# A change to a kernel

A Trainium2 kernel in Tile for eight cores. Each change is traced through the code before it is run; then its result is given, and at the end why.

## The inputs

From the reference program:

~~~python
D_MODEL = 2048
BATCH = 1
SEQ = 256
DEPTH = 2
N_HEADS = 16
HEAD_DIM = 128
N_KV_HEADS = 4
Q_GROUP = N_HEADS // N_KV_HEADS
ATT_WIDTH = N_HEADS * HEAD_DIM
KV_WIDTH = N_KV_HEADS * HEAD_DIM
MOBA_BLOCK = 256
MOBA_TOPK = 3
Q_CHUNK = 128
SWA_WINDOW = 128
SWA_BLOCK = 128
NUM_BUCKETS = 32
MAX_DISTANCE = 128
D_FF = 5504
CONV_WIDTH = 3
N_A_LAYERS = DEPTH // 2
N_B_LAYERS = DEPTH - N_A_LAYERS
ALPHA = (2.0 * DEPTH) ** 0.25
BETA = (8.0 * DEPTH) ** -0.25
LN_EPS = 1e-5
NEG = -1e30
kernel_name = "yoco_moba_swa_convffn_deepnorm"
_drawn_inputs = setup_float32
def setup_float32(seed: int = 0) -> dict:
    key = jax.random.key(0)
    ks = jax.random.split(key, 16)
    f32 = jnp.float32
    nrm = lambda k, shape, s: jax.random.normal(k, shape, f32) * s
    x = nrm(ks[0], (BATCH, SEQ, D_MODEL), 1.0)
    rel_bias = nrm(ks[1], (NUM_BUCKETS, N_HEADS), 0.5)
    qkv_scale = jnp.concatenate([jnp.ones((2 * ATT_WIDTH,), f32), jnp.full((ATT_WIDTH,), BETA, f32)])
    moba_w_qkv = nrm(ks[2], (N_A_LAYERS, D_MODEL, 3 * ATT_WIDTH), D_MODEL ** -0.5) * qkv_scale
    moba_w_o = nrm(ks[3], (N_A_LAYERS, ATT_WIDTH, D_MODEL), BETA * ATT_WIDTH ** -0.5)
    kv_scale = jnp.concatenate([jnp.ones((KV_WIDTH,), f32), jnp.full((KV_WIDTH,), BETA, f32)])
    swa_w_kv = nrm(ks[4], (D_MODEL, 2 * KV_WIDTH), D_MODEL ** -0.5) * kv_scale
    swa_w_q = nrm(ks[5], (N_B_LAYERS, D_MODEL, ATT_WIDTH), D_MODEL ** -0.5)
    swa_sinks = nrm(ks[6], (N_B_LAYERS, N_HEADS), 1.0)
    swa_w_o = nrm(ks[7], (N_B_LAYERS, ATT_WIDTH, D_MODEL), BETA * ATT_WIDTH ** -0.5)
    ffn_w_up = nrm(ks[8], (DEPTH, D_MODEL, 2 * D_FF), D_MODEL ** -0.5)
    ffn_conv_w = nrm(ks[9], (DEPTH, CONV_WIDTH, 2 * D_FF), CONV_WIDTH ** -0.5)
    ffn_conv_b = nrm(ks[10], (DEPTH, 2 * D_FF), 0.01)
    ffn_w_down = nrm(ks[11], (DEPTH, D_FF, D_MODEL), BETA * D_FF ** -0.5)
    ln_g = 1.0 + nrm(ks[12], (DEPTH, 2, D_MODEL), 0.02)
    ln_b = nrm(ks[13], (DEPTH, 2, D_MODEL), 0.02)
    return {"x": x, "rel_bias": rel_bias, "moba_w_qkv": moba_w_qkv, "moba_w_o": moba_w_o,
            "swa_w_kv": swa_w_kv, "swa_w_q": swa_w_q, "swa_sinks": swa_sinks, "swa_w_o": swa_w_o,
            "ffn_w_up": ffn_w_up, "ffn_conv_w": ffn_conv_w, "ffn_conv_b": ffn_conv_b,
            "ffn_w_down": ffn_w_down, "ln_g": ln_g, "ln_b": ln_b}
def setup_float32(seed=0):
    import zlib
    import numpy as np
    out = dict(_drawn_inputs(seed))
    spreads = {}
    factors = {'swa_sinks': 25.728, 'ffn_conv_b': 8.0, 'rel_bias': 2.822, 'swa_w_q': 2.747}
    for name, (base, spread) in spreads.items():
        noise = np.random.default_rng([zlib.crc32(name.encode()), seed]).standard_normal(out[name].shape)
        drawn = base * np.exp(spread * noise) if base else spread * noise
        out[name] = __import__('jax').numpy.asarray(drawn.astype(out[name].dtype))
    for name, factor in factors.items():
        out[name] = (out[name] * factor).astype(out[name].dtype)
    return out
def setup_inputs():
    return {k: jnp.asarray(v).astype(jnp.bfloat16) for k, v in setup_float32(0).items()}
~~~

## The kernel

This version passes the check below.

~~~python
import math
import ml_dtypes
import numpy as np
import concourse.bass as bass
from concourse import mybir
BF = mybir.dt.bfloat16
F32 = mybir.dt.float32
ACT = mybir.ActivationFunctionType
ALU = mybir.AluOpType
AX = mybir.AxisListType
GROUPS = [list(range(8))]
ALL8 = ("core_a", "core_b", "hbm")
D = 2048
KT = 16
HD = 128
DFF = 5504
CH = 688
ALPHA = 4.0 ** 0.25
EPS = 1e-5
NEG = -1e30
SCALE = HD ** -0.5
NV = 384
def input_shard_spec():
    return {
        "rel_bias": (None, ALL8),
        "moba_w_o": (None, ALL8, None),
        "swa_w_q": (None, None, ALL8),
        "swa_sinks": (None, ALL8),
        "swa_w_o": (None, ALL8, None),
        "ffn_w_down": (None, ALL8, None),
    }
def _bucket(n):
    n = max(n, 0)
    if n < 16:
        return n
    big = 16 + int(np.float32(np.log(np.float32(n) / np.float32(16))) / np.float32(math.log(8.0)) * np.float32(16))
    return min(big, 31)
def _onehot():
    oh = np.zeros((33, 2, NV), np.float32)
    for i in range(NV):
        d = 255 - i
        oh[_bucket(d), :, i] = 1.0
        if d < 0:
            oh[32, :, i] = NEG
        if d >= 128:
            oh[32, 1, i] = NEG
    return oh.astype(ml_dtypes.bfloat16)
def kernel(tc, ins, outs):
    nc = tc.nc
    out = outs[0]
    V, S, T, G = nc.vector, nc.scalar, nc.tensor, nc.gpsimd
    ident_d = nc.inline_tensor(np.eye(128, dtype=np.float32).astype(ml_dtypes.bfloat16), name="ident_d")
    bind = np.zeros((128, 128), np.float32)
    for p in range(128):
        bind[p, p % 16::16] = 1.0 / D
    bind_d = nc.inline_tensor(bind, name="bind_d")
    oh_d = nc.inline_tensor(_onehot(), name="oh_d")
    skew_d = nc.dram_tensor("skew_d", [128, 4 * NV], BF, kind="Internal")
    with (
        tc.sbuf_pool(name="wt", bufs=1) as wt,
        tc.sbuf_pool(name="cst", bufs=1) as cst,
        tc.sbuf_pool(name="act", bufs=2) as sb,
        tc.psum_pool(name="ps", bufs=1) as ps,
    ):
        def up_ps(shape, name, dt=F32):
            return ps.tile(shape, dt, tag="up", bufs=3, name=name)
        def dn_ps(shape, name, dt=F32):
            return ps.tile(shape, dt, tag="dn", bufs=2, name=name)
        def at_ps(shape, name, dt=F32):
            return ps.tile(shape, dt, tag="att", bufs=3, name=name)
        pid = nc.sync.partition_id()
        chain = []
        late = []
        cum = [0.0]
        eta = {}
        def wload(o, i):
            ins_ = nc.sync.dma_start(out=o, in_=i)
            if len(chain) >= 4:
                tc.add_manual_dep(
                    ins_.ins, chain[-4].ins.name,
                    mybir.DependencyInfo(mybir.DependencyClass.Sync, mybir.DependencyReason.DATA),
                    reason="load pacing",
                )
            chain.append(ins_)
            n = 2
            for d_ in o.shape:
                n *= d_
            cum[0] += n / 0.32e6
            return 3.6 + cum[0]
        scr0 = wt.tile([128, KT, CH], BF, tag="ug1", name="scr0")[:].rearrange("p k f -> p (k f)")
        scr1 = wt.tile([128, KT, CH], BF, tag="uv1", name="scr1")[:].rearrange("p k f -> p (k f)")
        ident = cst.tile([128, 128], BF, name="ident")
        nc.scalar.dma_start(out=ident[:], in_=ident_d[:])
        oh = scr1[0:33, 3072:3072 + 2 * NV].rearrange("p (a n) -> p a n", a=2)
        nc.scalar.dma_start(out=oh, in_=oh_d[:])
        rb = cst.tile([33, 2], BF, name="rb")
        nc.scalar.dma_start(out=rb[0:32, :], in_=ins["rel_bias"][:, :])
        bindt = cst.tile([128, 128], F32, name="bindt")
        nc.scalar.dma_start(out=bindt[:], in_=bind_d[:])
        x = ins["x"]
        xtok = []
        xa = scr0[:, 0:D]
        eta["x0a"] = wload(xa[:, 0:1024], x[0, 0:128, 0:1024])
        eta["x0b"] = wload(xa[:, 1024:2048], x[0, 0:128, 1024:2048])
        xtok.append(xa)
        wqkv = ins["moba_w_qkv"][0].rearrange("(k p) f -> p k f", p=128)
        wq0 = wt.tile([128, KT, 256], BF, tag="wa", name="wq0")
        wk0 = wt.tile([128, KT, 256], BF, tag="wb", name="wk0")
        wv0 = wt.tile([128, KT, 256], BF, tag="wc", name="wv0")
        for nm, w_, base in (("q0", wq0, 0), ("k0", wk0, 2048), ("v0", wv0, 4096)):
            for k0 in (0, 8):
                eta[nm] = wload(w_[:, k0:k0 + 8, :], wqkv[:, k0:k0 + 8, bass.ds(pid * 256 + base, 256)])
        xb = scr0[:, D:2 * D]
        eta["x1"] = wload(xb, x[0, 128:256, :])
        xtok.append(xb)
        def load_wo(src, tag, name):
            w = wt.tile([128, 2, D], BF, tag=tag, name=name)
            for h in range(2):
                eta[name] = wload(w[:, h, :], src[0, h * 128:(h + 1) * 128, :])
            return w
        wo0 = load_wo(ins["moba_w_o"], "wo0", "wo0")
        hres = []
        for hf in range(2):
            r_ = cst.tile([128, 256], BF, name=f"xres{hf}")
            wload(r_[:], x[0, bass.ds(pid * 16 + hf * 128, 16), :].rearrange("t (c f) -> c t f", c=8))
            hres.append(r_)
        gb = cst.tile([128, 8, 256], BF, name="gb")
        for i in range(4):
            for j, nm in enumerate(("ln_g", "ln_b")):
                src = ins[nm][i // 2, i % 2]
                ap = bass.AP(src.tensor, src.offset, [[256, 8], [0, 16], [1, 256]])
                if i == 0:
                    wload(gb[:, 2 * i + j, :], ap)
                else:
                    late.append((gb[:, 2 * i + j, :], ap))
        for o_, i_ in late:
            nc.scalar.dma_start(out=o_, in_=i_)
        crow = scr1[0:8, 0:2 * CH].rearrange("p (a n) -> p a n", a=2)
        for l in range(2):
            nc.sync.dma_start(
                out=crow[3 * l:3 * l + 3, :, :],
                in_=ins["ffn_conv_w"][l].rearrange("j (g f) -> j g f", g=2)[:, :, bass.ds(pid * CH, CH)],
            )
        nc.sync.dma_start(
            out=crow[6:8, :, :],
            in_=ins["ffn_conv_b"].rearrange("l (g f) -> l g f", g=2)[:, :, bass.ds(pid * CH, CH)],
        )
        def load_up(l):
            g = wt.tile([128, KT, CH], BF, tag=f"ug{l}", name=f"upg{l}")
            v = wt.tile([128, KT, CH], BF, tag=f"uv{l}", name=f"upv{l}")
            src = ins["ffn_w_up"][l].rearrange("(k p) f -> p k f", p=128)
            for c0, cn, ks in ((0, 256, 8), (256, 432, 4)):
                for w_, base in ((g, 0), (v, DFF)):
                    for k0 in range(0, KT, ks):
                        eta[f"u{l}_{c0}"] = wload(w_[:, k0:k0 + ks, c0:c0 + cn], src[:, k0:k0 + ks, bass.ds(pid * CH + base + c0, cn)])
            return g, v, wt.tile([128, KT, 128], BF, tag="wr", name=f"rem{l}")
        def load_down(l):
            a = wt.tile([128, 4, D], BF, tag="ug0" if l else "dn0a", name=f"dna{l}")
            b = wt.tile([128, 2, D], BF, tag="uv0" if l else "wc", name=f"dnb{l}")
            src = ins["ffn_w_down"][l]
            for k in range(4):
                wload(a[:, k, :], src[k * 128:(k + 1) * 128, :])
            wload(b[0:112, 0, :], src[512:624, :])
            nc.gpsimd.memset(b[0:64, 1, :], 0.0)
            eta[f"d{l}"] = wload(b[64:128, 1, :], src[624:688, :])
            return a, b
        wup = [None, None]
        wdn = [None, None]
        wup[0] = load_up(0)
        wdn[0] = load_down(0)
        wq1 = wt.tile([128, KT, 256], BF, tag="wa", name="wq1")
        sq = ins["swa_w_q"][0].rearrange("(k p) f -> p k f", p=128)
        for k0 in (0, 8):
            eta["q1"] = wload(wq1[:, k0:k0 + 8, :], sq[:, k0:k0 + 8, :])
        wkv1 = wt.tile([128, 2, KT, HD], BF, tag="wb", name="wkv1")
        skv = ins["swa_w_kv"].rearrange("(k p) f -> p k f", p=128)
        kvh = pid // 2
        for j in range(2):
            eta["kv1"] = wload(wkv1[:, j, :, :], skv[:, :, bass.ds(kvh * HD + j * 512, HD)])
        wo1 = load_wo(ins["swa_w_o"], "wo0", "wo1")
        wup[1] = load_up(1)
        wdn[1] = load_down(1)
        sink = cst.tile([128, 2], BF, name="sink")
        nc.scalar.dma_start(out=sink[:], in_=ins["swa_sinks"].broadcast_to([128, 2]))
        rbx = cst.tile([33, 2, 128], BF, name="rbx")
        vrep = scr1[:, 1536:1536 + 4 * NV].rearrange("p (a n) -> p a n", a=4)
        biast = cst.tile([128, 4, 256], BF, name="biast")
        scal = cst.tile([128, 11, 8], F32, name="scal")
        mhalf = cst.tile([128, 1], F32, name="mhalf")
        recv = [cst.tile([128, 8, 256], BF, name=f"recv{h}") for h in range(2)]
        hT = [cst.tile([128, 8, 256], BF, name=f"hT{h}") for h in range(2)]
        qTs = [cst.tile([128, 2, 128], BF, name=f"qT{h}") for h in range(2)]
        kTs = [cst.tile([128, 2, 256], BF, name="kT0"), cst.tile([128, 1, 256], BF, name="kT1")]
        vts = [cst.tile([128, 2, 256], BF, name="vt0"), cst.tile([128, 2, 128], BF, name="vt1")]
        ubuf = [cst.tile([128, 11, 130], BF, name=f"ub{h}") for h in range(2)]
        gact = [cst.tile([128, 6, 128], BF, name=f"ga{h}") for h in range(2)]
        xT = [scr0[:, (2 + h) * D:(3 + h) * D].rearrange("p (k t) -> p k t", k=KT) for h in range(2)]
        U = 0.064
        def g_setup():
            yield 0, 0, 0
            V.memset(rb[32:33, :], 1.0)
            V.memset(mhalf[:], -0.5)
            V.memset(ubuf[0][:, :, 0:2], 0.0)
            for h in range(2):
                G.memset(gact[h][:], 0.0)
            V.tensor_copy(rbx[:], rb[:].unsqueeze(2).broadcast_to([33, 2, 128]))
            yield 0, 1.2, 4.5
            for l in range(2):
                for h in range(2):
                    p_ = at_ps([128, NV], "vps")
                    T.matmul(p_[:], lhsT=rbx[:, h, :], rhs=oh[:, l, :], start=True, stop=True)
                    V.tensor_copy(vrep[:, 2 * l + h, :], p_[:])
            nc.scalar.dma_start(out=skew_d[:, :], in_=vrep.rearrange("p a b -> p (a b)"))
            for q in range(4):
                ap = bass.AP(skew_d[:, :].tensor, 127 + q * NV, [[4 * NV - 1, 128], [1, 256]])
                nc.scalar.dma_start(out=biast[:, q, :], in_=ap)
            yield 0, 1.0, eta["wo0"] + 1.5
            cps = at_ps([128, 11, 8], "cps", BF)
            for i in range(5):
                n = 112 if i == 4 else 128
                for gi in range(2):
                    T.transpose(cps[0:n, 2 * i + gi, :], crow[:, gi, i * 128:i * 128 + n], ident[0:8, 0:8])
            for gi in range(2):
                T.transpose(cps[64 * gi:64 * gi + 64, 10, :], crow[:, gi, 624:688], ident[0:8, 0:8])
            for s0, s1, n in ((0, 8, 128), (8, 10, 112), (10, 11, 128)):
                V.tensor_copy(scal[0:n, s0:s1, :], cps[0:n, s0:s1, :])
        def src(l, hf, k):
            if l == 0:
                return xT[hf][:, k, :]
            return hT[hf][:, :, k * 16:(k + 1) * 16]
        def ksrc(hf, k):
            return hT[hf][:, :, k * 16:(k + 1) * 16]
        done = set()
        def g_xT(hf):
            for b in range(2):
                yield 0, 8 * U, eta["x0a" if b == 0 else "x0b"] if hf == 0 else eta["x1"]
                p_ = up_ps([128, 8, 128], "xtp", BF)
                for j in range(8):
                    k = b * 8 + j
                    T.transpose(p_[:, j, :], xtok[hf][:, k * 128:(k + 1) * 128], ident[:])
                V.tensor_copy(xT[hf][:, b * 8:b * 8 + 4, :], p_[:, 0:4, :])
                S.copy(xT[hf][:, b * 8 + 4:b * 8 + 8, :], p_[:, 4:8, :])
        def g_proj(l, hf):
            wq = wq0 if l == 0 else wq1
            nk = 2 if l == 0 else 1
            qp = at_ps([128, 2, 128], "qp")
            for h in range(2):
                yield 0, 16 * U, eta[f"q{l}"]
                for k in range(KT):
                    T.matmul(qp[:, h, :], lhsT=wq[:, k, h * 128:(h + 1) * 128], rhs=src(l, hf, k), start=k == 0, stop=k == KT - 1)
            S.copy(qTs[hf][:], qp[:])
            kp = at_ps([128, nk, 128], "kp")
            for h in range(nk):
                yield 0, 16 * U, eta["k0" if l == 0 else "kv1"]
                for k in range(KT):
                    w_ = wk0[:, k, h * 128:(h + 1) * 128] if l == 0 else wkv1[:, 0, k, :]
                    T.matmul(kp[:, h, :], lhsT=w_, rhs=src(l, hf, k), start=k == 0, stop=k == KT - 1)
            V.tensor_copy(kTs[l][:, :, hf * 128:(hf + 1) * 128], kp[:])
            yield 0, 16 * nk * U, eta["v0" if l == 0 else "kv1"]
            vp = at_ps([128, nk * 128], "vp")
            for k in range(KT):
                if l == 0:
                    T.matmul(vp[:], lhsT=src(l, hf, k), rhs=wv0[:, k, :], start=k == 0, stop=k == KT - 1)
                else:
                    T.matmul(vp[:], lhsT=wkv1[:, 1, k, :], rhs=src(l, hf, k), start=k == 0, stop=k == KT - 1)
            if l == 0:
                S.copy(vts[l][:, hf, :], vp[:])
            else:
                vT = sb.tile([128, 128], BF, tag="vT", name="vT")
                S.copy(vT[:], vp[:])
                vT_[hf] = vT
        vT_ = [None, None]
        def g_attn(l, hf, res):
            nb = hf + 1
            nk = nb * 128
            ext = l
            if hf:
                assert ("v", l, 0) in done
            yield 0, 0.1 * nb, 0
            sp = at_ps([128, 2, nk], "sp")
            for h in range(2):
                T.matmul(sp[:, h, :], lhsT=qTs[hf][:, h, :], rhs=kTs[l][:, h if l == 0 else 0, 0:nk], start=True, stop=True)
            L = sb.tile([128, 2, 257], F32, tag="L", bufs=1, name="L")
            V.scalar_tensor_tensor(L[:, :, 0:nk], sp[:], SCALE, biast[:, 2 * l:2 * l + 2, 256 - nk:256], ALU.mult, ALU.add)
            if ext:
                V.tensor_copy(L[:, :, nk:nk + 1], sink[:].unsqueeze(2))
            nmx = sb.tile([128, 2], F32, tag="nmx", name="nmx")
            V.tensor_reduce(nmx[:], L[:, :, 0:nk + ext], AX.X, ALU.max, negate=True)
            P = sb.tile([128, 2, 257], BF, tag="P", name="P")
            sm = sb.tile([128, 2], F32, tag="sm", name="sm")
            for h in range(2):
                S.activation(P[:, h, 0:nk + ext], L[:, h, 0:nk + ext], ACT.Exp, bias=nmx[:, h:h + 1], accum_out=sm[:, h:h + 1])
            rs = sb.tile([128, 2], F32, tag="rs", name="rs")
            V.reciprocal(rs[:], sm[:])
            P2 = sb.tile([128, 2, 256], BF, tag="P2", name="P2")
            for h in range(2):
                V.tensor_scalar(P2[:, h, 0:nk], P[:, h, 0:nk], rs[:, h:h + 1], None, ALU.mult)
            if l == 1:
                yield 0.3, 0.06, 0
                vtp = at_ps([128, 128], "vtp", BF)
                T.transpose(vtp[:], vT_[hf][:], ident[:])
                V.tensor_copy(vts[l][:, hf, :], vtp[:])
            done.add(("v", l, hf))
            yield 2.3 + 0.4 * nb, 0.1 * nb, 0
            tp = at_ps([128, 2, nb, 128], "tp", BF)
            for h in range(2):
                for b in range(nb):
                    T.transpose(tp[:, h, b, :], P2[:, h, b * 128:(b + 1) * 128], ident[:])
            PT = sb.tile([128, 2, 2, 128], BF, tag="PT", name="PT")
            V.tensor_copy(PT[:, :, 0:nb, :], tp[:])
            yield 0.6, 0.1 * nb, 0
            op = at_ps([128, 2, 128], "op")
            for h in range(2):
                for b in range(nb):
                    v_ = vts[l][:, b, h * 128:(h + 1) * 128] if l == 0 else vts[l][:, b, :]
                    T.matmul(op[:, h, :], lhsT=v_, rhs=PT[:, h, b, :], start=b == 0, stop=b == nb - 1)
            oT = sb.tile([128, 2, 128], BF, tag="oT", name="oT")
            S.copy(oT[:], op[:])
            res.append(oT)
        def g_contract(cc, sem, hf, lhs, rhs, ks, e, w0):
            part = sb.tile([128, D], BF, tag="big", name="part")
            inc = 0
            for n in range(4):
                yield w0 if n == 0 else 0, 4 * len(ks) * U, e
                p_ = dn_ps([128, 512], "dnp")
                for k in ks:
                    T.matmul(p_[:], lhsT=lhs(k), rhs=rhs(k, n), start=k == ks[0], stop=k == ks[-1])
                b0 = n * 512
                S.copy(part[:, b0:b0 + 256], p_[:, 0:256])
                V.tensor_copy(part[:, b0 + 256:b0 + 512], p_[:, 256:512])
                if n % 2:
                    c = n // 2
                    inc += cc.remote_dma_broadcast_einops(
                        recv[hf][64 * c:64 * c + 64], part[:, c * 1024:(c + 1) * 1024], remote_sem=sem,
                        rearrange="R (S t) (c f) -> S (c t) R f", sizes=dict(c=4),
                    )
            cc.wait_inc(sem, inc, acquire=[recv[hf][:]])
        def g_norm(cc, sem, hf, ln, last):
            yield 2.9, 0, 0
            rv = recv[hf]
            t4 = sb.tile([128, 4, 256], BF, tag="t4", bufs=1, name="t4")
            V.tensor_tensor(t4[:], rv[:, 0:4, :], rv[:, 4:8, :], ALU.add)
            t2 = sb.tile([128, 2, 256], BF, tag="t2", bufs=1, name="t2")
            V.tensor_tensor(t2[:], t4[:, 0:2, :], t4[:, 2:4, :], ALU.add)
            red = sb.tile([128, 256], F32, tag="red", bufs=1, name="red")
            V.tensor_tensor(red[:], t2[:, 0, :], t2[:, 1, :], ALU.add)
            y = sb.tile([128, 256], F32, tag="y", name="y")
            st = sb.tile([128, 2], F32, tag="st", name="st")
            V.scalar_tensor_tensor(y[:], hres[hf][:], ALPHA, red[:], ALU.mult, ALU.add, accum_out=st[:, 0:1])
            sqj = sb.tile([128, 256], BF, tag="sqj", bufs=1, name="sqj")
            S.activation(sqj[:], y[:], ACT.Square, accum_out=st[:, 1:2])
            yield 2.2, 0.1, 0
            mp = at_ps([128, 2], "mp")
            T.matmul(mp[:], lhsT=bindt[:], rhs=st[:], start=True, stop=True)
            mv = sb.tile([128, 4], F32, tag="mv", name="mv")
            V.tensor_copy(mv[:, 0:2], mp[:])
            V.tensor_tensor(mv[:, 2:3], mv[:, 0:1], mv[:, 0:1], ALU.mult)
            V.scalar_tensor_tensor(mv[:, 3:4], mv[:, 1:2], EPS, mv[:, 2:3], ALU.add, ALU.subtract)
            rstd = sb.tile([128, 1], F32, tag="rstd", name="rstd")
            G.tensor_tensor(rstd[:], mv[:, 3:4], mhalf[:], ALU.pow)
            z = sb.tile([128, 256], F32, tag="z", name="z")
            V.scalar_tensor_tensor(z[:], y[:], mv[:, 0:1], gb[:, 2 * ln, :], ALU.subtract, ALU.mult)
            hb = sb.tile([128, 256], BF, tag="hb", name="hb")
            V.scalar_tensor_tensor(hb[:], z[:], rstd[:], gb[:, 2 * ln + 1, :], ALU.mult, ALU.add)
            if last:
                inc = cc.remote_dma_broadcast_einops(hT[hf][:], hb[:], remote_sem=sem, repeat="R p f -> S p R f")
                cc.wait_inc(sem, inc, acquire=[hT[hf][:]])
                yield 4.5, 0, 0
                for c in range(8):
                    (nc.sync if c % 2 else nc.scalar).dma_start(
                        out=out[0, hf * 128:(hf + 1) * 128, c * 256:(c + 1) * 256].rearrange("(r t) f -> t r f", t=16),
                        in_=hT[hf][16 * c:16 * c + 16],
                    )
                return
            yield 1.9, 0.15, 0
            tp = at_ps([128, 2, 128], "ltp", BF)
            for j in range(2):
                T.transpose(tp[:, j, :], hb[:, j * 128:(j + 1) * 128], ident[:])
            snd = sb.tile([128, 256], BF, tag="snd", name="snd")
            sv = snd[:].rearrange("p (c j t) -> p j c t", c=8, j=2)
            tv = tp[:].rearrange("p j (c t) -> p j c t", c=8)
            V.tensor_copy(sv[:, 0], tv[:, 0])
            S.copy(sv[:, 1], tv[:, 1])
            inc = cc.remote_dma_broadcast_einops(hT[hf][:], snd[:], remote_sem=sem, repeat="R p f -> S p R f")
            cc.wait_inc(sem, inc, acquire=[hT[hf][:]])
            hf32 = sb.tile([128, 256], F32, tag=f"hr{hf}", bufs=1, name="hf32")
            V.scalar_tensor_tensor(hf32[:], z[:], rstd[:], gb[:, 2 * ln + 1, :], ALU.mult, ALU.add)
            hres[hf] = hf32
            yield 3.0, 0, 0
        def g_up(l, hf):
            g, v, rm = wup[l]
            ub = ubuf[hf]
            ga = gact[hf]
            wc = lambda s, j, n: scal[0:n, s, 3 * l + j:3 * l + j + 1]
            bc = lambda s, n: scal[0:n, s, 6 + l:7 + l]
            for i in (0, 1, 2, 3, 5, 4):
                n = 112 if i == 4 else 128
                slots = (2 * i, 2 * i + 1) if i < 5 else (10,)
                if hf == 0 and i == 3:
                    assert l == 0 or ("up", 0, 1) in done
                    V.tensor_copy(rm[:, :, 0:64], g[:, :, 624:688])
                    V.tensor_copy(rm[:, :, 64:128], v[:, :, 624:688])
                p_ = up_ps([128, 2, 128], "upp")
                for j, s in enumerate(slots):
                    yield 0, 16 * U, eta[f"u{l}_0"] if i < 2 else eta[f"u{l}_256"] + (0.7 if i == 5 else 0)
                    for k in range(KT):
                        lh = rm[:, k, :] if i == 5 else (g, v)[j][:, k, i * 128:i * 128 + n]
                        T.matmul(p_[0:n, j, :], lhsT=lh, rhs=ksrc(hf, k), start=k == 0, stop=k == KT - 1)
                s0, s1 = slots[0], slots[-1] + 1
                if hf == 1:
                    assert ("up", l, 0, i) in done
                    V.tensor_copy(ub[0:n, s0:s1, 0:2], ubuf[0][0:n, s0:s1, 128:130])
                elif l == 1:
                    assert ("up", 0, 1, i) in done
                S.copy(ub[0:n, s0:s1, 2:130], p_[0:n, 0:len(slots), :])
                cv = []
                for j, s in enumerate(slots):
                    t = sb.tile([128, 128], BF, tag=f"cv{j}", name="cv")
                    S.activation(t[0:n], p_[0:n, j, :], ACT.Identity, scale=wc(s, 2, n), bias=bc(s, n))
                    V.scalar_tensor_tensor(t[0:n], ub[0:n, s, 1:129], wc(s, 1, n), t[0:n], ALU.mult, ALU.add)
                    V.scalar_tensor_tensor(t[0:n], ub[0:n, s, 0:128], wc(s, 0, n), t[0:n], ALU.mult, ALU.add)
                    cv.append(t)
                gl = sb.tile([128, 128], BF, tag="gl", name="gl")
                if i == 5:
                    S.activation(gl[64:128], cv[0][0:64], ACT.Gelu_apprx_tanh)
                    V.tensor_tensor(ga[64:128, 5, :], cv[0][64:128], gl[64:128], ALU.mult)
                else:
                    S.activation(gl[0:n], cv[0][0:n], ACT.Gelu_apprx_tanh)
                    V.tensor_tensor(ga[0:n, i, :], cv[1][0:n], gl[0:n], ALU.mult)
                done.add(("up", l, hf, i))
            done.add(("up", l, hf))
        def g_down(cc, sem, l, hf):
            a, b = wdn[l]
            ga = gact[hf]
            def lhs(k):
                return ga[0:112, 4, :] if k == 4 else ga[:, k, :]
            def rhs(k, n):
                c = slice(n * 512, (n + 1) * 512)
                if k < 4:
                    return a[:, k, c]
                return b[0:112, 0, c] if k == 4 else b[:, 1, c]
            yield from g_contract(cc, sem, hf, lhs, rhs, (0, 1, 2, 3, 5, 4), eta[f"d{l}"], 1.5)
        def g_wo(cc, sem, l, hf, oT):
            w = wo0 if l == 0 else wo1
            yield from g_contract(cc, sem, hf, lambda k: oT[:, k, :], lambda k, n: w[:, k, n * 512:(n + 1) * 512], (0, 1), eta[f"wo{l}"], 0.6)
        prio = [3, 1, 0]
        def g_stream(cc, hf, sems):
            yield from g_xT(hf)
            for l in range(2):
                prio[hf] = 5 - hf
                yield from g_proj(l, hf)
                res = []
                yield from g_attn(l, hf, res)
                yield from g_wo(cc, next(sems), l, hf, res[0])
                prio[hf] = 7 - hf
                yield from g_norm(cc, next(sems), hf, 2 * l, False)
                prio[hf] = 1 - hf
                yield from g_up(l, hf)
                prio[hf] = 3 - hf
                yield from g_down(cc, next(sems), l, hf)
                prio[hf] = 7 - hf
                yield from g_norm(cc, next(sems), hf, 2 * l + 1, l == 1)
        def merge(gens):
            pe = 0.0
            pend = []
            for i, g_ in enumerate(gens):
                pend.append([i, 0.0, next(g_)])
            while pend:
                best = None
                for p_ in pend:
                    i, end, (w_, d_, m_) = p_
                    rdy = max(end + w_, m_)
                    st_ = max(rdy, pe) if d_ else rdy
                    key = (max(st_, pe) if st_ <= pe else st_, -prio[i])
                    if best is None or key < best[0]:
                        best = (key, p_, st_)
                _, p_, st_ = best
                d_ = p_[2][1]
                if d_:
                    pe = st_ + d_
                p_[1] = st_ + d_
                try:
                    p_[2] = next(gens[p_[0]])
                except StopIteration:
                    pend.remove(p_)
        with tc.collective(
            replica_groups=GROUPS, shared_outs=[t[:] for t in (*recv, *hT)], sems=16
        ) as cc:
            sl = list(cc.sems)
            E_ = mybir.EngineType
            with tc.manual_schedule(engines={E_.PE, E_.Activation, E_.DVE, E_.Pool}):
                merge([g_stream(cc, 0, iter(sl[:8])), g_stream(cc, 1, iter(sl[8:])), g_setup()])
~~~

## The check

Each version is built for the chip and then run in the instruction-level simulator with its race detector on. The run must end, and the outputs must be finite and agree with the reference within bounds. A version can fail by a data race, a semaphore race, a deadlock, NaN or inf, wrong values, a read of memory that it has not written, or a refusal by the build. The simulator fills memory that was never written with NaN and refuses most reads of bytes that still belong to an earlier tile. Tile gives a tile its slot at its first write; tiles of one tag take their slots in the order in which the code first writes them, while other ready work may be reordered; a deadlock over slots is found when the kernel is built.

## Change 1, to the kernel above

~~~diff
--- before.py
+++ after.py
@@ -69,15 +69,17 @@
         def at_ps(shape, name, dt=F32):
             return ps.tile(shape, dt, tag="att", bufs=3, name=name)
         pid = nc.sync.partition_id()
+        pida = nc.scalar.partition_id()
         chain = []
         late = []
         cum = [0.0]
         eta = {}
         def wload(o, i):
             ins_ = nc.sync.dma_start(out=o, in_=i)
-            if len(chain) >= 4:
+            dep = 5 if len(chain) < 12 else 3
+            if len(chain) >= dep:
                 tc.add_manual_dep(
-                    ins_.ins, chain[-4].ins.name,
+                    ins_.ins, chain[-dep].ins.name,
                     mybir.DependencyInfo(mybir.DependencyClass.Sync, mybir.DependencyReason.DATA),
                     reason="load pacing",
                 )
@@ -97,6 +99,8 @@
         nc.scalar.dma_start(out=rb[0:32, :], in_=ins["rel_bias"][:, :])
         bindt = cst.tile([128, 128], F32, name="bindt")
         nc.scalar.dma_start(out=bindt[:], in_=bind_d[:])
+        sink = cst.tile([128, 2], BF, name="sink")
+        nc.scalar.dma_start(out=sink[:], in_=ins["swa_sinks"].broadcast_to([128, 2]))
         x = ins["x"]
         xtok = []
         xa = scr0[:, 0:D]
@@ -119,32 +123,30 @@
                 eta[name] = wload(w[:, h, :], src[0, h * 128:(h + 1) * 128, :])
             return w
         wo0 = load_wo(ins["moba_w_o"], "wo0", "wo0")
-        hres = []
-        for hf in range(2):
-            r_ = cst.tile([128, 256], BF, name=f"xres{hf}")
-            wload(r_[:], x[0, bass.ds(pid * 16 + hf * 128, 16), :].rearrange("t (c f) -> c t f", c=8))
-            hres.append(r_)
+        hres = [cst.tile([128, 256], BF, name=f"xres{hf}") for hf in range(2)]
         gb = cst.tile([128, 8, 256], BF, name="gb")
-        for i in range(4):
-            for j, nm in enumerate(("ln_g", "ln_b")):
-                src = ins[nm][i // 2, i % 2]
-                ap = bass.AP(src.tensor, src.offset, [[256, 8], [0, 16], [1, 256]])
-                if i == 0:
-                    wload(gb[:, 2 * i + j, :], ap)
-                else:
-                    late.append((gb[:, 2 * i + j, :], ap))
-        for o_, i_ in late:
-            nc.scalar.dma_start(out=o_, in_=i_)
         crow = scr1[0:8, 0:2 * CH].rearrange("p (a n) -> p a n", a=2)
-        for l in range(2):
-            nc.sync.dma_start(
-                out=crow[3 * l:3 * l + 3, :, :],
-                in_=ins["ffn_conv_w"][l].rearrange("j (g f) -> j g f", g=2)[:, :, bass.ds(pid * CH, CH)],
-            )
-        nc.sync.dma_start(
-            out=crow[6:8, :, :],
-            in_=ins["ffn_conv_b"].rearrange("l (g f) -> l g f", g=2)[:, :, bass.ds(pid * CH, CH)],
-        )
+        def load_small(part):
+            if part == 0:
+                for hf in range(2):
+                    nc.scalar.dma_start(
+                        out=hres[hf][:],
+                        in_=x[0, bass.ds(pida * 16 + hf * 128, 16), :].rearrange("t (c f) -> c t f", c=8),
+                    )
+                for l in range(2):
+                    nc.scalar.dma_start(
+                        out=crow[3 * l:3 * l + 3, :, :],
+                        in_=ins["ffn_conv_w"][l].rearrange("j (g f) -> j g f", g=2)[:, :, bass.ds(pida * CH, CH)],
+                    )
+                nc.scalar.dma_start(
+                    out=crow[6:8, :, :],
+                    in_=ins["ffn_conv_b"].rearrange("l (g f) -> l g f", g=2)[:, :, bass.ds(pida * CH, CH)],
+                )
+            for i in range(part, part + 1) if part == 0 else range(1, 4):
+                for j, nm in enumerate(("ln_g", "ln_b")):
+                    s_ = ins[nm][i // 2, i % 2]
+                    ap = bass.AP(s_.tensor, s_.offset, [[256, 8], [0, 16], [1, 256]])
+                    nc.scalar.dma_start(out=gb[:, 2 * i + j, :], in_=ap)
         def load_up(l):
             g = wt.tile([128, KT, CH], BF, tag=f"ug{l}", name=f"upg{l}")
             v = wt.tile([128, KT, CH], BF, tag=f"uv{l}", name=f"upv{l}")
@@ -176,12 +178,11 @@
         skv = ins["swa_w_kv"].rearrange("(k p) f -> p k f", p=128)
         kvh = pid // 2
         for j in range(2):
-            eta["kv1"] = wload(wkv1[:, j, :, :], skv[:, :, bass.ds(kvh * HD + j * 512, HD)])
+            for k0 in (0, 8):
+                eta["kv1"] = wload(wkv1[:, j, k0:k0 + 8, :], skv[:, k0:k0 + 8, bass.ds(kvh * HD + j * 512, HD)])
         wo1 = load_wo(ins["swa_w_o"], "wo0", "wo1")
         wup[1] = load_up(1)
         wdn[1] = load_down(1)
-        sink = cst.tile([128, 2], BF, name="sink")
-        nc.scalar.dma_start(out=sink[:], in_=ins["swa_sinks"].broadcast_to([128, 2]))
         rbx = cst.tile([33, 2, 128], BF, name="rbx")
         vrep = scr1[:, 1536:1536 + 4 * NV].rearrange("p (a n) -> p a n", a=4)
         biast = cst.tile([128, 4, 256], BF, name="biast")
@@ -210,11 +211,15 @@
                     p_ = at_ps([128, NV], "vps")
                     T.matmul(p_[:], lhsT=rbx[:, h, :], rhs=oh[:, l, :], start=True, stop=True)
                     V.tensor_copy(vrep[:, 2 * l + h, :], p_[:])
+            yield 0.3, 0, 0
             nc.scalar.dma_start(out=skew_d[:, :], in_=vrep.rearrange("p a b -> p (a b)"))
+            yield 0, 0, 9.0
+            load_small(0)
+            yield 3.8, 0, 0
             for q in range(4):
                 ap = bass.AP(skew_d[:, :].tensor, 127 + q * NV, [[4 * NV - 1, 128], [1, 256]])
                 nc.scalar.dma_start(out=biast[:, q, :], in_=ap)
-            yield 0, 1.0, eta["wo0"] + 1.5
+            yield 0, 1.0, 16.0
             cps = at_ps([128, 11, 8], "cps", BF)
             for i in range(5):
                 n = 112 if i == 4 else 128
@@ -224,6 +229,8 @@
                 T.transpose(cps[64 * gi:64 * gi + 64, 10, :], crow[:, gi, 624:688], ident[0:8, 0:8])
             for s0, s1, n in ((0, 8, 128), (8, 10, 112), (10, 11, 128)):
                 V.tensor_copy(scal[0:n, s0:s1, :], cps[0:n, s0:s1, :])
+            yield 0, 0, 40.0
+            load_small(1)
         def src(l, hf, k):
             if l == 0:
                 return xT[hf][:, k, :]
@@ -336,7 +343,7 @@
                     )
             cc.wait_inc(sem, inc, acquire=[recv[hf][:]])
         def g_norm(cc, sem, hf, ln, last):
-            yield 2.9, 0, 0
+            yield 3.6, 0, 0
             rv = recv[hf]
             t4 = sb.tile([128, 4, 256], BF, tag="t4", bufs=1, name="t4")
             V.tensor_tensor(t4[:], rv[:, 0:4, :], rv[:, 4:8, :], ALU.add)
@@ -349,7 +356,7 @@
             V.scalar_tensor_tensor(y[:], hres[hf][:], ALPHA, red[:], ALU.mult, ALU.add, accum_out=st[:, 0:1])
             sqj = sb.tile([128, 256], BF, tag="sqj", bufs=1, name="sqj")
             S.activation(sqj[:], y[:], ACT.Square, accum_out=st[:, 1:2])
-            yield 2.2, 0.1, 0
+            yield 2.4, 0.1, 0
             mp = at_ps([128, 2], "mp")
             T.matmul(mp[:], lhsT=bindt[:], rhs=st[:], start=True, stop=True)
             mv = sb.tile([128, 4], F32, tag="mv", name="mv")
~~~

### Trace

**1. Hunks in order.**
- `pida = nc.scalar.partition_id()`: a core index held for the scalar queue.
- `wload` pacing: `chain[-4]` becomes `dep = 5 if len(chain) < 12 else 3`.
- `sink` tile and its DMA move up, still on the scalar queue.
- The loads of `hres`, `gb` and `crow` leave the prologue. `load_small(0)` writes `hres`, `crow`, `gb[:, 0:2]`; `load_small(1)` writes `gb[:, 2:8]`.
- The `wkv1` load splits into k halves of 8.
- `g_setup` gains yields and calls both parts of `load_small`; the `cps` yield becomes `0, 1.0, 16.0`.
- `g_norm`: waits 2.9 to 3.6 and 2.2 to 2.4, which only the `merge` model uses.

**2. Pacing.** For load 5, `chain[-5]` is load 0; at length 12, `chain[-3]` is load 9. Every index exists and every edge points backwards on the sync queue, so these edges alone form no cycle. Closed.

**3. `wkv1` and `sink`.** The halves 0:8 and 8:16 for j=0,1 cover all of `[128, 2, 16, 128]`, and source and destination are both `[128, 8, 128]`. `sink` is still written before `V.tensor_copy(L[:, :, nk:nk + 1], ...)`. Closed.

**4. `crow` in `scr1`.** Per partition `crow` takes elements 0 to 1376, `vrep` 1536 to 3072 and `oh` 3072 to 3840, so they are disjoint. `upv1` shares tag `uv1`, and its loads now precede the `crow` writes in the code. Can that cycle? `upv1` waits for the release of `scr1`, whose last accessors are the `vrep` DMA and the `cps` transposes. These need the scalar queue and early PE work, none of which reads `upv1`. The passing code already accessed `vrep` and `crow` after that trace point. The operands are SBUF and DRAM on a queue that may issue plain copies. No cycle.

**5. New question: do the moved writes come before their reads in code order?** The generators emit instructions in the order `merge` picks them. A write emitted after a read becomes a write-after-read dependency and cannot supply that read. The order is fixed by arithmetic at build time, so it can be run by hand. The key is `max(rdy, pe)`, then `-prio`; equal keys go to the earlier entry in `pend`, and setup is the last entry with prio 0.

**6. Etas** (3.6 + bytes/0.32e6): x0a 4.419, x0b 5.238, q0 8.515, k0 11.792, v0 15.069, x1 16.707, wo0 19.984, u0_0 26.538, u0_256 37.597, d0 46.403.

**7. First trips.**
- Setup runs at 0. Stream 0 transposes at 4.419, giving pe 4.931.
- Setup's bias matmuls take pe to 6.131; the second transpose takes it to 6.643. Setup then issues the skew store (rdy 6.431).
- q h0 ends at 9.539. Setup is ready at 9.0 but ties at 9.539 and loses to prio 5. q h1 ends at 10.563.
- The next k is at 11.792, so setup wins at 10.563: `load_small(0)`.
- k ends at 13.840; v waits for 15.069, so setup emits the `biast` loads.
- v ends at 17.117, and only then does attention of stream 0 read `biast`.

`hres`, `gb[:, 0:2]` and `biast` are therefore emitted in time.

**8. Middle trips.**
- Stream 0's attention starts at 17.117. Stream 1 transposes and projects between its steps. Stream 0's wo runs 22.537 to 24.585; its norm is ready at 28.185.
- Stream 1's v ends at 26.633 and the first step of its attention at 26.833; its next step is ready at 29.933. Setup takes the gap: `cps`, pe 27.833. Setup now waits at `yield 0, 0, 40.0`.
- Stream 0's norm (ln 0) has steps at 28.185, 30.585 and 33.069, then waits until 36.219. `crow` and `scal` are ready for the up projection that follows.
- Stream 1's wo ends at 33.731; its norm is ready at 37.331.

**9. Does setup ever get its turn after 40.0?** It wins only when no stream is ready at the current `pe`.
- Stream 0's up (prio 1) starts at 36.219, with slots ending at 37.243, 38.267, 39.291 and 40.315. Stream 1's norm matmul goes to 40.415.
- At 40.415 stream 0 is ready with prio 1 against setup's 0, so setup loses.
- Slots continue: 41.439, 42.463; stream 1's transposes to 42.613; then 43.637, 44.661, 45.685. Stream 1's norm finishes (rdy 45.613) and it enters up with `prio[hf] = 1 - hf`, which is 0.
- Stream 0's last two slots end at 46.709 and 47.733. Its down waits 1.5, to 49.233.
- At 47.733 stream 1 and setup both have key (47.733, 0). `key < best[0]` is strict, so stream 1, earlier in `pend`, wins. Its slots end at 48.757 and 49.781.
- Stream 0's down (prio 3) takes four steps of 6·4·0.064 = 1.536, to 55.925. Its norm is then ready at 59.525.
- Stream 1's up fills: 56.949, 57.973, 58.997, 60.021. Stream 0's norm step is taken with end 59.525; its next yield of 2.4 makes it ready at 61.925.
- Stream 1 goes on: 61.045, 62.069. Only eight of its eleven up slots are spent, so it was ready throughout.
- At 62.069 stream 0, prio 7, wins.

**10. What that step emits.** With `ln` = 1, `V.scalar_tensor_tensor(z[:], y[:], mv[:, 0:1], gb[:, 2 * ln, :], ...)` reads `gb[:, 2, :]`, and `hb` reads `gb[:, 3, :]`. Only `load_small(1)` writes those bytes, and setup still stands before it. Could the DMA run early anyway? Its writes come later in the code than the read of the same bytes, so the tracked dependency makes them wait for it. The removed `late` loop had written these rows in the prologue.

**11. Could another write have filled them?** `gb` is its own tile in `cst` with `bufs=1`, and `load_small(0)` touches only indices 0 and 1. Those rows hold nothing at the read; the simulator has NaN there. The outcome is the same on every core and in every schedule, as all cores run one emitted order.

**12. Remaining places.** The longer `g_norm` yields act only through the order of `merge`'s picks. No semaphore count changes, and both `cc.wait_inc` forms are untouched.

**13. Weighing.** The order of `crow`, `hres` and `biast` holds. The certain fault is starvation: the setup step of `yield 0, 0, 40.0` never finds the PE model idle before stream 0's second norm reads `gb[:, 2]`. The forecast is a read of never-written SBUF; the NaN it spreads into `z` and `hb` is the consequence.

Verdict before the run: it reads memory that it has not written, or goes out of bounds (chance of passing: 4 in 100).

### Result

The version read memory that it had not written, or went out of bounds.

~~~text
concourse.bass_interp.WorkerFailure: Worker process crashed during simulation: 1 (exit code 1), 2 (exit code 1), 5 (exit code 1), 6 (exit code 1), 7 (exit code 1), 8 (exit code 1)
Worker 1 raised RuntimeError: Attempt to read data for sbuf tensor gb_138 (id: 18) accessed memory that's uninitialized
(The other workers' errors are in this exception's `raised`, and on stderr.)
~~~

## Trying a fix

Steps 9 to 11 found this: the message's `gb_138` is tile `gb`, whose row 2 is read while `load_small(1)` waits behind `yield 0, 0, 40.0`. The repair must emit those loads earlier; directly after the `cps` copies they depend on no later gap and stay outside the prologue.

~~~diff
--- before.py
+++ after.py
@@ -230,5 +230,4 @@
             for s0, s1, n in ((0, 8, 128), (8, 10, 112), (10, 11, 128)):
                 V.tensor_copy(scal[0:n, s0:s1, :], cps[0:n, s0:s1, :])
-            yield 0, 0, 40.0
             load_small(1)
         def src(l, hf, k):
~~~

Setup resumes for `cps` before the model's 27.833 and now emits all six remaining `gb` loads in that same turn. The first reads of rows 2 and 3 come at 62.069, so they depend on those writes. The loads touch fresh bytes of `gb`, add no PE time and no tile, and leave every stream's order alone. The remaining risk is a fault in the moved `pida` loads or the scalar queue that the first failure hid, which seems small. Chance of passing: 91 in 100.

The patched version passed the check.

The run confirms that moving the `gb` writes ahead of their reads in code order is enough; it was not run on a chip. The patch cures the fault. It gives up only the model's hold until 40.0. `load_small(0)` and the `biast` loads still rely on gaps in the picks, which the present numbers provide. The patched `gb` loads rely on one as well, the gap at 26.833 in which setup gets its `cps` turn. No hunk of the change was tested alone.

## Why change 1 failed

`merge` picks by `max(rdy, pe)`, then `-prio`, and code order is the order of its picks. A dependency tracked in that order can make a later write wait for a read, but cannot let it supply that read. Before the change, the prologue loop over `late` wrote rows 2 to 7 before any generator ran. On a chip stale SBUF bytes would serve as scale and shift, so it is harmed too (not run).

The trace in hindsight. Steps 9 and 10 decided it, and their order of picks recounts, as do the load times of step 6. The consequence weighed in step 13 was not seen: the simulator stopped at the read itself, before NaN could spread into `z` and `hb`. The patched version shows that the new pacing of step 2 and the moved `crow` writes of step 4 build and run together in the simulator.

To carry over. When a load moves from a prologue into a generator whose place in the code is chosen by a priority model, run the picks with real numbers, ties included, and check that the load is emitted before the first read of its bytes.
